# A change to a kernel

A Trainium2 kernel in raw Bass. Each change is traced through the code before it is run; then its result is given, and at the end why.

## The inputs

From the reference program:

~~~python
D_MODEL = 2048
BATCH = 1
SEQ = 256
DEPTH = 1
GRID_W = 64
CTX_LEN = 256
D_MIX = D_MODEL
HEAD_DIM = 128
D_ATTN = D_MIX // 2
N_Q_HEADS = D_ATTN // HEAD_DIM
N_KV_HEADS = 2
Q_PER_KV = N_Q_HEADS // N_KV_HEADS
D_KV = N_KV_HEADS * HEAD_DIM
WINDOW = 128
BLOCK = 128
D_GMLP = D_MIX // 4
N_GMLP_HEADS = D_GMLP // HEAD_DIM
GMLP_CHUNK = 128
D_CONV = D_MIX - D_ATTN - D_GMLP
CONV_WIDTH = 31
Q_END = D_ATTN
K_END = Q_END + D_KV
V_END = K_END + D_KV
G_END = V_END + 2 * D_GMLP
D_IN = G_END + 2 * D_CONV
N_EXPERTS = 16
N_EXPERT_GROUPS = 4
EXPERTS_PER_GROUP = N_EXPERTS // N_EXPERT_GROUPS
TOP_K = 2
D_EXPERT = 1024
ROPE_THETA = 10000.0
EPS = 1e-6
NEG_INF = -1e30
kernel_name = 'hybrid_parallel_heads_dit_block'
_drawn_inputs = setup_inputs
def setup_inputs(seed: int = 0) -> dict:
    key = jax.random.key(seed)
    ks = jax.random.split(key, 26)
    f32 = jnp.float32
    D = D_MODEL
    def nrm(k, shape, s):
        return jax.random.normal(k, shape, f32) * s
    return {
        'x': nrm(ks[0], (BATCH, SEQ, D), 1.0),
        'c': nrm(ks[1], (BATCH, D), 1.0),
        'ctx': nrm(ks[2], (BATCH, CTX_LEN, D), 1.0),
        'c_ctx': nrm(ks[3], (D,), 1.0),
        'w_mod': nrm(ks[4], (DEPTH, D, 6 * D), 0.5 * D ** -0.5),
        'b_mod': nrm(ks[5], (DEPTH, 6 * D), 0.02),
        'norm_mix_g': 1.0 + nrm(ks[6], (DEPTH, D), 0.02),
        'norm_ffn_g': 1.0 + nrm(ks[7], (DEPTH, D), 0.02),
        'w_in': nrm(ks[8], (DEPTH, D, D_IN), D ** -0.5),
        'w_out': nrm(ks[9], (DEPTH, D_MIX, D), D_MIX ** -0.5),
        'q_norm_g': 1.0 + nrm(ks[10], (DEPTH, HEAD_DIM), 0.02),
        'k_norm_g': 1.0 + nrm(ks[11], (DEPTH, HEAD_DIM), 0.02),
        'attn_sink': nrm(ks[12], (DEPTH, N_Q_HEADS), 0.5),
        'gmlp_ln_g': 1.0 + nrm(ks[13], (DEPTH, D_GMLP), 0.02),
        'gmlp_ln_b': nrm(ks[14], (DEPTH, D_GMLP), 0.02),
        'gmlp_w_s': nrm(ks[15], (DEPTH, N_GMLP_HEADS, GMLP_CHUNK, GMLP_CHUNK), GMLP_CHUNK ** -0.5),
        'gmlp_b_s': 1.0 + nrm(ks[16], (DEPTH, N_GMLP_HEADS, GMLP_CHUNK), 0.02),
        'conv_w': nrm(ks[17], (DEPTH, CONV_WIDTH, D_CONV), CONV_WIDTH ** -0.5),
        'conv_b': nrm(ks[18], (DEPTH, D_CONV), 0.02),
        'conv_ln_g': 1.0 + nrm(ks[19], (DEPTH, D_CONV), 0.02),
        'conv_ln_b': nrm(ks[20], (DEPTH, D_CONV), 0.02),
        'w_router': nrm(ks[21], (D, N_EXPERTS), D ** -0.5),
        'router_bias': nrm(ks[22], (N_EXPERTS,), 0.01),
        'w_gate': nrm(ks[23], (DEPTH, N_EXPERTS, D, D_EXPERT), D ** -0.5),
        'w_up': nrm(ks[24], (DEPTH, N_EXPERTS, D, D_EXPERT), D ** -0.5),
        'w_down': nrm(ks[25], (DEPTH, N_EXPERTS, D_EXPERT, D), D_EXPERT ** -0.5),
    }
def setup_inputs(seed=0):
    import zlib
    import numpy as np
    out = dict(_drawn_inputs(seed))
    spreads = {}
    factors = {'norm_mix_g': 5.218,
     'q_norm_g': 24.207,
     'k_norm_g': 25.789,
     'attn_sink': 8.0,
     'gmlp_ln_g': 33.024,
     'gmlp_ln_b': 34.322,
     'gmlp_b_s': 32.171,
     'conv_b': 64.0,
     'conv_ln_g': 200.0,
     'conv_ln_b': 64.0,
     'norm_ffn_g': 8.0,
     'router_bias': 7.804}
    for name, (base, spread) in spreads.items():
        noise = np.random.default_rng([zlib.crc32(name.encode()), seed]).standard_normal(out[name].shape)
        drawn = base * np.exp(spread * noise) if base else spread * noise
        out[name] = __import__('jax').numpy.asarray(drawn.astype(out[name].dtype))
    for name, factor in factors.items():
        out[name] = (out[name] * factor).astype(out[name].dtype)
    return out
~~~

## The kernel

This version passes the check below. Parts that the changes do not touch are left out, as marked.

~~~python
from contextlib import ExitStack
import numpy as np
import concourse.bass as bass
from concourse import mybir
F32 = mybir.dt.float32
I32 = mybir.dt.int32
ALU = mybir.AluOpType
ACT = mybir.ActivationFunctionType
AX = mybir.AxisListType
P = 128
D = 2048
KT = D // P
SEQ = 256
TT = SEQ // P
HD = 128
NH, NKV = 8, 2
GRID_W = 64
CW = 31
PAD = CW // 2
NE, NG, EPG = 16, 4, 4
FE = 1024
EPS = 1e-6
BIG = 1e30
N = 512
SLOTS = 8
PRE_SLOTS = 6
HALF = D // 2
FIRST = 20
HALF_SLOTS = 4
CH = 2048
BASE, REST = 64, 32
BLK = BASE + REST
NBLK = -(-SEQ // BLK)
CAND = NBLK * NE
JOBS = NE + (2 * SEQ - NE) // BLK + 1
JCH = 24
GROUPS = [("a", 2560), ("g", 3072), ("q0", 0), ("kv", 1024), ("q1", 512), ("v", 2048), ("u", 1536)]
A_, G_, Q0_, KV_, Q1_, V_, U_ = range(7)
def make_schedule():
    seq = [("mod", 0, 0, c) for c in range(4)] + [("tok", 0)]
    seq += [("mod", 0, 1, 0), ("mod", 0, 1, 1), ("tok", 1), ("mod", 0, 1, 2), ("mod", 0, 1, 3),
            ("ext", 0, 0), ("tok", 2), ("ext", 0, 1), ("tok", 3)]
    for b in range(4):
        mods = [("mod", b + 1, p, c) for p in range(2) for c in range(4)] if b < 3 else []
        win = [[("win", g, 4 * b + i) for i in range(4)] for g in (A_, G_, Q0_)]
        seq += mods[0:3] + win[0]
        seq += mods[3:6] + win[1][0:2] + [("ext", b + 1, 0)] * (b < 3) + win[1][2:4]
        seq += mods[6:8] + win[2][0:2] + [("ext", b + 1, 1)] * (b < 3) + win[2][2:4]
    after = {
        (KV_, 3): [("convsum",), ("qT", 0)], (Q1_, 0): [("convsq",), ("half", 0)], (Q1_, 1): [("kT",)], (V_, 2): [("qT", 1)],
    }
    halves = {1: 1, 4: 2, 7: 3}
    hpos = 0
    for g in range(KV_, 7):
        for c in range(4):
            busy = (g, c) >= (Q1_, 3) and hpos < NH
            seq += [("win", g, 4 * c + i) for i in range(3)]
            if busy:
                seq.append(("head", hpos, 1))
            seq.append(("win", g, 4 * c + 3))
            seq += after.get((g, c), [])
            if busy:
                seq.append(("head", hpos, 2))
                hpos += 1
            if (g, c) >= (Q1_, 2) and hpos < NH:
                seq.append(("head", hpos, 0))
                if hpos in halves:
                    seq.append(("half", halves[hpos]))
    seq += [("spatial",), ("bcast", 0), ("bcast", 1)]
    gate = [("gate", k) for k in range(KT)]
    after = {(0, 0): [("bcast", 2), ("bcast", 3)], (0, 1): [("gated",)], (1, 1): [("half", 4)],
             (2, 1): gate[0:1], (2, 2): gate[1:2], (2, 3): gate[2:3], (3, 0): [("half", 5)] + gate[3:5],
             (3, 1): [("shift",), ("logits", 0)] + gate[5:7], (3, 2): [("logits", 1)] + gate[7:9],
             (3, 3): [("shift_rows",), ("logits", 2)] + gate[9:11]}
    for g in range(4):
        for c in range(4):
            seq.append(("wout", g, c))
            if g and c == 0:
                seq.append(("hT", g - 1))
            seq += after.get((g, c), [])
    seq += [("hT", 3)] + gate[11:12] + [("logits", 3)] + gate[12:15] + [("route", 1)] + gate[15:16]
    return seq + [("route", 2), ("route", 3)]
SCHEDULE = make_schedule()
CHUNK_STEPS = [s for s in SCHEDULE if s[0] in ("mod", "wout", "gate") or (s[0] == "win" and s[2] % 4 == 0)]
NPRE = len(CHUNK_STEPS)
NUMBER = {s: n for n, s in enumerate(CHUNK_STEPS)}
def constants():
    p = np.arange(P)[:, None]
# ... lines 89 to 92 left out
    col = np.tile(np.arange(GRID_W, dtype=f), rows)
# ... lines 94 to 123 left out
CONST_AT, ALL_COLS, _ = constants()
CONST_COLS = CONST_AT["cos"][0]
def build(nc, x, c, ctx, c_ctx, w_mod, b_mod, norm_mix_g, norm_ffn_g, w_in, w_out, q_norm_g, k_norm_g,
          attn_sink, gmlp_ln_g, gmlp_ln_b, gmlp_w_s, gmlp_b_s, conv_w, conv_b, conv_ln_g, conv_ln_b,
          w_router, router_bias, w_gate, w_up, w_down, consts, out):
    with ExitStack() as stack:
        def sb(name, shape, dt=F32):
            return stack.enter_context(nc.sbuf_tensor(name, shape, dt))
        def sem(name):
            return stack.enter_context(nc.semaphore(name))
# ... lines 134 to 138 left out
        halves = sb("halves", [P, 2, HALF])
        modrow = sb("modrow", [P, 2, N])
# ... lines 141 to 151 left out
        w_sT = sb("w_sT", [P, 4, P])
# ... lines 153 to 171 left out
        def k_(name):
            at, n = CONST_AT[name]
            if at >= CONST_COLS:
                return heads[:, at - CONST_COLS:at - CONST_COLS + n]
            return const[:, at:at + n]
        ident, ones = k_("ident"), k_("ones")
# ... lines 178 to 182 left out
        def part(buf, at, n):
            return buf[:, at:at + n]
# ... lines 185 to 187 left out
        hT = [part(bufA, 0, 512), part(nT_all, tail + 3840, 256)]
# ... lines 189 to 192 left out
        w_s = work[:, 0:N].rearrange("p (h q) -> p h q", h=4)
        conv_rows = work[0:CW + 1, N:2 * N]
# ... lines 195 to 213 left out
        ps = stack.enter_context(nc.psum_tensor("ps", [P, 8, N], F32))
        Z = [ps[:, i, :] for i in range(4)]
        S = [ps[:, 4, :], ps[:, 5, :]]
        C = [ps[:, 2, :], ps[:, 3, :]]
        T, M = ps[:, 6, :], ps[:, 7, :]
# ... lines 219 to 221 left out
        rows_in, const_in, tok_in, ctx_in, setup_in, misc_in, wr_in = (sem(s) for s in (
            "rows_in", "const_in", "tok_in", "ctx_in", "setup_in", "misc_in", "wr_in"))
        half_in = [sem(f"half_in{i}") for i in range(HALF_SLOTS)]
        bias_in, half_zero = sem("bias_in"), sem("half_zero")
        half_step, half_done, half_saved = sem("half_step"), sem("half_done"), sem("half_saved")
        shift_done = sem("shift_done")
        gate_done, gate_saved = sem("gate_done"), sem("gate_saved")
# ... lines 229 to 234 left out
        setupT_done, wsT_saved, convc_saved = sem("setupT_done"), sem("wsT_saved"), sem("convc_saved")
# ... lines 236 to 249 left out
        gelu_v, v_ready, spatial_done, mixed_saved, gelu_u, gated, gatedT_done, gatedT_saved = (
            sem(s) for s in ("gelu_v", "v_ready", "spatial_done", "mixed_saved", "gelu_u", "gated",
                             "gatedT_done", "gatedT_saved"))
        bcast_done, bcast_saved = sem("bcast_done"), sem("bcast_saved")
# ... lines 254 to 260 left out
        oh_ready, gathered, xg_ready, silu_saved, hidden_ready = (sem(s) for s in (
            "oh_ready", "gathered", "xg_ready", "silu_saved", "hidden_ready"))
# ... lines 263 to 265 left out
        dve_step, spread_saved = sem("dve_step"), sem("spread_saved")
        def save_outputs(eng, copy, odd, wide):
            for q in (odd, 2 + odd):
                if wide:
                    copy(outs[BASE:BLK, q * N:(q + 1) * N], Db[1][REST * q:REST * (q + 1), :])
                copy(outs[0:BASE, q * N:(q + 1) * N], Db[0][BASE * (q // 2):BASE * (q // 2 + 1), odd, :]) \
                    .then_inc(o_dve if odd else o_act, 1)
        block = stack.enter_context(nc.Block())
        def place(n):
            return (n - NPRE) % PRE_SLOTS
        def job_place(i):
            return (i + PRE_SLOTS) % SLOTS
        def slot(n):
            return ring[:, place(n), :]
        def used_chunk(n):
            return PRE_SLOTS + n + 1
        def used(g):
            return used_chunk(NUMBER["win", g, 12])
        def used_out(g):
            return used_chunk(NUMBER["wout", g, 3])
        def used_job(i):
            return used_chunk(NPRE + i)
        dve_count = [0]
        def link(ins):
            dve_count[0] += 1
            ins.then_inc(dve_step, 1)
            nc.vector.wait_ge(dve_step, dve_count[0])
        @block.sync
        def _(sp):
# ... lines 295 to 297 left out
            sp.dma_start(rows[76:108, :], b_mod[:, 0:2 * D].rearrange("o (k p) -> (o k) p", p=P)).then_inc(rows_in, 16)
            sp.dma_start(conv_rows[0:CW, :], conv_w).then_inc(setup_in, 16)
            sp.dma_start(conv_rows[CW:CW + 1, :], conv_b).then_inc(setup_in, 16)
            sp.dma_start(w_s, gmlp_w_s.rearrange("h p q -> p h q")).then_inc(setup_in, 16)
            for n, (kind, *at) in enumerate(CHUNK_STEPS):
                sp.wait_ge(slot_free, n + 1)
# ... lines 304 to 341 left out
        def _(pool):
            pool.memset(silu_c[:], 0.0).then_inc(zeroed, 1)
            pool.memset(yT[:], 0.0).then_inc(zeroed, 1)
            pool.memset(small[:, 63:64], 0.0).then_inc(slot_free, PRE_SLOTS)
            pool.memset(small[:, 61:62], 0.0).then_inc(summed, 4)
            pool.dma_start(heads[:, 0:ALL_COLS - CONST_COLS], consts[:, CONST_COLS:ALL_COLS]).then_inc(misc_in, 16)
            for dst, v in ((qk_gain[:, 0, :], q_norm_g), (qk_gain[:, 1, :], k_norm_g), (sink[:], attn_sink)):
                pool.dma_start(dst, v.broadcast_to([P, v.shape[1]])).then_inc(misc_in, 16)
            for b in range(4):
                pool.wait_ge(scale_done, b + 1)
                for k in range(4 * b, 4 * b + 4):
                    pool.tensor_scalar(nT[:, k, SEQ:2 * SEQ], nT[:, k, SEQ:2 * SEQ], scale_mix[:, k, 1:2],
                                       modcol[:, 0, k, 1:2], ALU.mult, ALU.add).then_inc(nC_ready, 1)
            for dst, v in ((rbias[:], router_bias), (gm_gb[:, 0, :], gmlp_ln_g), (gm_gb[:, 1, :], gmlp_ln_b)):
                pool.dma_start(dst, v.broadcast_to([P, v.shape[1]])).then_inc(wr_in, 16)
            pool.dma_start(wr[:], w_router.rearrange("(k p) e -> p k e", p=P)).then_inc(wr_in, 16)
            def start_half(i):
                pool.wait_ge(half_free, i + 1)
                pool.memset(halves[:, i % 2, :], 0.0).then_inc(half_zero, 1)
                pool.wait_ge(half_zero, i + 1)
                col = 2 * D + i * HALF
                pool.dma_start(halves[0:1, i % 2, :], b_mod[:, col:col + HALF]).then_inc(bias_in, 16)
            def load_rows(m):
                if m % KT == 0:
                    start_half(m // KT)
                pool.wait_ge(half_step, m + 1)
                col = 2 * D + m // KT * HALF
                pool.dma_start(half_slots[:, m % HALF_SLOTS, :], w_mod[m % KT * P:(m % KT + 1) * P, col:col + HALF]) \
                    .then_inc(half_in[m % HALF_SLOTS], 16)
            pool.memset(small[:, 60:61], 0.0).then_inc(half_free, 2)
            pool.memset(small[:, 59:60], 0.0).then_inc(half_step, HALF_SLOTS)
            for m in range(HALF_SLOTS):
                load_rows(m)
            for m in range(FIRST):
                if m % KT == 0:
                    pool.wait_ge(bias_in, 16 * (m // KT + 1))
                pool.wait_ge(half_scaled, m + 1)
                total = halves[:, m // KT % 2, :]
                pool.tensor_tensor(total, total, half_slots[:, m % HALF_SLOTS, :], ALU.add).then_inc(half_step, 1)
                pool.wait_ge(half_step, HALF_SLOTS + m + 1)
                load_rows(m + HALF_SLOTS)
            for m in range(FIRST + HALF_SLOTS, 5 * KT):
                load_rows(m)
            pool.wait_ge(slot_free, used(U_))
            pool.memset(nT_all[:, 0:TT * D], 0.0).then_inc(y_zeroed, 1)
            for m in range(5 * KT, 6 * KT):
                load_rows(m)
            for i in (6, 7):
                start_half(i)
        @block.tensor
        def _(pe):
            pe.wait_ge(const_in, 16)
            pe.wait_ge(rows_in, 16 * 8)
            pe.transpose(S[0][:, 0:108], rows[:], ident[0:108, 0:108]).then_inc(rowsT_done, 1)
            pe.wait_ge(setup_in, 16 * 3)
            for q in range(4):
                pe.transpose(S[1][:, q * 32:q * 32 + 32], conv_rows[:, q * P:(q + 1) * P], ident[0:32, 0:32])
            for h in range(4):
                mm = pe.transpose(T[:, h * P:(h + 1) * P], w_s[:, h, :], ident)
            mm.then_inc(setupT_done, 1)
            pe.wait_ge(silu_done, 1)
            for step in SCHEDULE:
                kind = step[0]
                n = NUMBER.get(step if kind != "win" else (kind, step[1], step[2] // 4 * 4))
                if n is not None:
                    pe.wait_ge(landed[place(n)], 16 * len(range(n, -1, -PRE_SLOTS)))
                if kind == "mod":
                    b, p, c4 = step[1:]
                    if c4 == 0:
                        if b:
                            pe.wait_ge(modcol_saved, 2 * b + p - 1)
                        elif p:
                            pe.wait_ge(wsT_saved, 1)
                    for i in range(4):
                        mm = pe.matmul((T if p else M)[32 * i:32 * i + 32, :], silu_c[:, 4 * c4 + i, :],
# ... lines 417 to 419 left out
                    b, p = step[1:]
                    pe.wait_ge(row_saved, 2 * b + p + 1)
                    for q in range(4):
                        mm = pe.matmul((T if p else M)[:, 2 * q:2 * q + 2], modrow[:, p, q * P:(q + 1) * P],
                                       k_("sel"), start=True, stop=True)
                    mm.then_inc(ext_done, 1)
                elif kind == "tok":
                    t = step[1]
                    pe.wait_ge(scaled, t + 1)
                    for q in range(4):
                        if t >= 1:
                            pe.wait_ge(tokT_act if q % 2 else tokT_dve, 2 * (t - 1) + q // 2 + 1)
                        for i in range(4):
# ... lines 433 to 435 left out
                elif kind == "half":
                    i = step[1]
                    pe.wait_ge(half_step, HALF_SLOTS + KT * (i + 1))
                    if i == 0:
                        pe.wait_ge(modcol_saved, 8)
                    else:
                        pe.wait_ge(half_saved, i)
                    if i == 4:
                        pe.wait_ge(bcast_saved, 4)
                    if i < 2:
                        for r in range(2):
                            b = 2 * (i % 2) + r
                            mm = pe.matmul(M[32 * b:32 * b + 32, :], ones[:, 0:32],
                                           halves[:, i % 2, r * N:(r + 1) * N], start=True, stop=True)
# ... lines 450 to 454 left out
                elif kind == "gate":
# ... lines 456 to 460 left out
                    if k == KT - 1:
                        pe.wait_ge(bias_in, 16 * 8)
                        for i in range(4):
                            mm = pe.matmul(C[1][32 * i:32 * i + 32, :], ones[:, 0:32],
                                           halves[:, i // 2, (i % 2) * N:(i % 2 + 1) * N], start=False, stop=True)
                        mm.then_inc(gate_done, 1)
                elif kind == "bcast":
                    i = step[1]
                    if i == 0:
                        pe.wait_ge(half_saved, 4)
                    else:
                        pe.wait_ge(bcast_saved, i)
                    pe.matmul(M, k_("spread")[:, i * P:(i + 1) * P], modrow[:, 0, :], start=True, stop=True) \
                        .then_inc(bcast_done, 1)
                elif kind == "win":
                    g, k = step[1:]
# ... lines 477 to 583 left out
                elif kind == "gated":
                    pe.wait_ge(gated, 1)
                    for t in range(TT):
                        for h in range(4):
# ... lines 588 to 634 left out
                elif kind == "logits":
                    g = step[1]
                    pe.wait_ge(hT_saved, g + 1)
                    pe.wait_ge(half_saved, 6)
                    for k in range(4 * g, 4 * g + 4):
                        for t in range(TT):
# ... lines 641 to 645 left out
                elif kind == "route":
# ... lines 647 to 669 left out
                    else:
# ... lines 671 to 678 left out
                        pe.matmul(Z[0][0:1, 256 + JOBS:256 + 2 * JOBS], vcol[:, 2:3], onehot_j[:],
                                  start=True, stop=True).then_inc(table_done, 1)
            def gather(half):
                for k in range(8 * half, 8 * half + 8):
                    for t in range(TT):
                        mm = pe.matmul(Xb[:, k // 4, (k % 4) * BLK:(k % 4 + 1) * BLK],
                                       tokens[:, t, k * P:(k + 1) * P], oh_in[:, t, :],
                                       start=(t == 0), stop=(t == TT - 1))
                mm.then_inc(gathered, 1)
            def experts(j, wide):
                def arrived(i):
                    at = job_place(i)
                    before = sum(place(n) == at for n in range(NPRE))
                    pe.wait_ge(landed[at], j * (16 * JCH // SLOTS) + 16 * (before + i // SLOTS + 1))
                    return ring[:, at, :]
                pe.wait_ge(xg_ready, j + 1)
                for m, out_b in ((0, Gb), (1, Ub)):
                    for i in range(8):
                        w = arrived(8 * m + i).rearrange("p (k f) -> p k f", k=2)
                        for kk in range(2):
                            k = 2 * i + kk
                            for f in range(2):
                                mm = pe.matmul(out_b[0][BASE * f:BASE * (f + 1), :], xg[:, k, 0:BASE],
                                               w[:, kk, f * N:(f + 1) * N], start=(k == 0), stop=(k == KT - 1))
# ... lines 703 to 721 left out
                for i in range(8):
# ... lines 723 to 731 left out
                    mm.then_inc(slot_free, 1)
                pe.wait_ge(xg_ready, j + 2)
                rows_used = BLK if wide else BASE
                for t in range(TT):
# ... lines 736 to 749 left out
            for i in range(4):
                if i == 0:
                    pe.wait_ge(gate_saved, 1)
                elif i > 1:
                    pe.wait_ge(bcast_saved, 3 + i)
                pe.matmul(C[i % 2], k_("spread")[:, i * P:(i + 1) * P], modrow[:, 0, :], start=True, stop=True) \
                    .then_inc(bcast_done, 1)
            pe.wait_ge(bcast_saved, 8)
            with pe.Fori(0, jobs) as j:
                wide = pe.value_load(n_i[0:1, bass.ds(j + JOBS, 1)], min_val=0, max_val=1)
                with pe.If(wide):
                    experts(j, True)
                with pe.Else():
                    experts(j, False)
        @block.scalar
        def _(act):
# ... lines 766 to 769 left out
                act.dma_start(tokens[:, t, :], (x if t < TT else ctx)[(t % TT) * P:(t % TT + 1) * P, :]) \
                    .then_inc(tok_in if t < TT else ctx_in, 16)
            act.wait_ge(zeroed, 1)
            act.wait_ge(rowsT_done, 1)
            act.activation(silu_c[:, :, 0:2], S[0][:, 0:32].rearrange("p (r k) -> p k r", r=2), ACT.Silu) \
                .then_inc(silu_done, 1)
            act.wait_ge(setupT_done, 1)
            copy(w_sT[:].rearrange("p h q -> p (h q)"), T).then_inc(wsT_saved, 1)
            for t in range(2 * TT):
                if t % TT == 0:
                    act.wait_ge(ctx_in if t else tok_in, 16 * TT)
                nowhere = ring[:, PRE_SLOTS + t % TT, :] if t >= TT else nT_all[:, t * D:(t + 1) * D]
                act.activation(nowhere, tokens[:, t, :], ACT.Square,
                               accum_out=ss[:, t:t + 1]).then_inc(sumsq_done, 1)
            def save_tokT(t):
                for q in (1, 3):
                    act.wait_ge(tokT_done, 4 * t + q + 1)
                    copy(nT[:, 4 * q:4 * q + 4, t * P:(t + 1) * P], Z[q].rearrange("p (k t) -> p k t", k=4)) \
                        .then_inc(tokT_act, 1)
            def save_rows(b, p):
                act.wait_ge(slot_free, used_chunk(NUMBER["mod", b, p, 3]))
                copy(modrow[:, p, :], T if p else M).then_inc(row_saved, 1)
            save_rows(0, 0)
            save_tokT(0)
# ... lines 794 to 801 left out
            act.wait_ge(slot_free, used(A_))
            copy(bufA[:], ps[:, 0:2, :]).then_inc(a_saved, 1)
            act.wait_ge(slot_free, used(G_))
            act.activation(bufB[:], ps[:, 2:4, :], ACT.Sigmoid).then_inc(g_saved, 1)
            def squares(idx, bank):
                if idx:
                    act.wait_ge(rope_done, idx)
                act.activation(work[:].rearrange("p (t n) -> p t n", t=TT), ps[:, bank:bank + 2, :], ACT.Square) \
                    .then_inc(sq_saved, 1)
            def save_half(i):
                act.wait_ge(half_free, i + 3)
                if i < 2:
                    at = 64 * (i % 2)
                    copy(modrow[at:at + 64, 0, :], M[at:at + 64, :]).then_inc(half_saved, 1)
                else:
                    at = 8 * (i % 2)
                    copy(modcol[:, 2 + i // 2, at:at + 8, 0], M[:, 0:8]).then_inc(half_saved, 1)
            act.wait_ge(slot_free, used(Q0_))
            act.wait_ge(setupT_done, 1)
            squares(0, 4)
            for m in range(FIRST):
# ... lines 823 to 825 left out
            def save_qT(g):
                act.wait_ge(headT_done, 3 if g else 1)
                for t in range(TT):
                    last = copy(qT[:, 4 * g:4 * g + 4, t * P:(t + 1) * P], S[t].rearrange("p (h t) -> p h t", h=4))
                last.then_inc(headT_saved, 1)
# ... lines 831 to 834 left out
            act.activation(w4, ps[:, 0:4, 0:SEQ], ACT.Square).then_inc(sq_saved, 1)
            copy(vtok[:, 0:2], ps[:, 0:2, SEQ:N]).then_inc(v_saved, 1)
            copy(vtok[:, 2:4], ps[:, 2:4, SEQ:N]).then_inc(v_saved, 1)
            act.wait_ge(centred, 1)
            act.activation(bufA[:], bufB[:], ACT.Square).then_inc(csq_saved, 1)
            save_half(0)
            act.wait_ge(headT_done, 2)
            copy(kT[:, :, 0:SEQ], C[0].rearrange("p (h t) -> p h t", h=NKV))
            copy(kT[:, :, SEQ:N], C[1].rearrange("p (h t) -> p h t", h=NKV)).then_inc(headT_saved, 1)
            act.wait_ge(cnorm, 1)
            for q in range(4):
# ... lines 846 to 848 left out
            def exps(h):
                act.wait_ge(neg_max, h + 1)
                if h:
                    act.wait_ge(pT_done, 2 * h)
                for t in range(TT):
                    act.activation(probs[:, t, :], C[t], ACT.Exp, bias=small[:, 2 + t:3 + t], scale=HD ** -0.5,
                                   accum_out=small[:, 4 + t:5 + t]).then_inc(exp_done, 1)
                for t in range(TT):
                    act.activation(small[:, 6 + t:7 + t], sink[:, h:h + 1], ACT.Exp, bias=small[:, 2 + t:3 + t]) \
                        .then_inc(exp_done, 1)
            def save_pT(h):
                if h:
                    act.wait_ge(pv_done, h)
                for t in range(TT):
                    act.wait_ge(pT_done, 2 * h + t + 1)
                    copy(probsT[:, :, t * P:(t + 1) * P], (C[0] if t else T).rearrange("p (k t) -> p k t", k=4)) \
                        .then_inc(pT1_saved if t else pT0_saved, 1)
            def save_pv(h):
                act.wait_ge(pv_done, h + 1)
                copy(mixT[:, h, :], C[1][:, 0:SEQ]).then_inc(pv_saved, 1)
            for h in range(NH):
                exps(h)
                if h == 1:
                    act.wait_ge(slot_free, used(Q1_))
                    squares(2, 4)
                if h == 3:
                    save_qT(1)
                if h == 5:
                    act.wait_ge(slot_free, used(V_))
                    act.activation(bufA[:], ps[:, 0:2, :], ACT.Gelu_apprx_tanh).then_inc(gelu_v, 1)
                if h in (1, 4, 7):
                    save_half(h // 3 + 1)
                save_pT(h)
                save_pv(h)
            act.wait_ge(slot_free, used(U_))
            act.activation(bufB[:], ps[:, 4:6, :], ACT.Gelu_apprx_tanh).then_inc(gelu_u, 1)
            for i in range(4):
                act.wait_ge(bcast_done, i + 1)
                copy(gate_b[:, i * N:(i + 1) * N], M).then_inc(bcast_saved, 1)
            act.wait_ge(gatedT_done, 1)
            for t in range(TT):
                last = copy(mixT[:, 8:12, t * P:(t + 1) * P], (C[0] if t else T).rearrange("p (h t) -> p h t", h=4))
            last.then_inc(gatedT_saved, 1)
            for g in range(4):
                act.wait_ge(h_ready, g + 1)
                if g:
                    act.wait_ge(hsq_done, 2 * g)
                for t in range(TT):
                    act.activation(probs[:, t, :], tokens[:, t, g * N:(g + 1) * N], ACT.Square,
                                   accum_out=hsq[:, t, g:g + 1]).then_inc(hsq_done, 1)
# ... lines 899 to 907 left out
            jobs = act.value_load(n_i[0:1, 2 * JOBS:2 * JOBS + 1], min_val=1, max_val=JOBS - 1)
            def save_tokens(half):
                for k in range(8 * half, 8 * half + 8):
                    last = act.activation(xg[:, k, :], Xb[:, k // 4, (k % 4) * BLK:(k % 4 + 1) * BLK], ACT.Identity,
                                          bias=modcol[:, 3, k, 0:1], scale=scale_ffn[:, k:k + 1])
                return last
            def job_evac(j, wide):
# ... lines 915 to 922 left out
                act.wait_ge(gathered, j * 2 + 3)
                save_tokens(0)
                act.wait_ge(gathered, j * 2 + 4)
                save_tokens(1).then_inc(xg_ready, 1)
                act.wait_ge(slot_free, j * JCH + used_job(23))
                save_outputs(act, copy, 0, wide)
            act.wait_ge(gathered, 2)
            save_tokens(0)
            save_tokens(1).then_inc(xg_ready, 1)
            act.wait_ge(gate_done, 1)
            copy(modrow[:, 0, :], C[1]).then_inc(gate_saved, 1)
            for i in range(4):
                act.wait_ge(bcast_done, 5 + i)
                copy(gate_b[:, i * N:(i + 1) * N], C[i % 2]).then_inc(bcast_saved, 1)
            with act.Fori(0, jobs) as j:
                wide = act.value_load(n_i[0:1, bass.ds(j + JOBS, 1)], min_val=0, max_val=1)
                with act.If(wide):
                    job_evac(j, True)
                with act.Else():
                    job_evac(j, False)
        @block.vector
        def _(dve):
            tt, ts, stt = nc.vector.tensor_tensor, nc.vector.tensor_scalar, nc.vector.scalar_tensor_tensor
            def rsqrt(y, v, tmp):
                link(ts(y.bitcast(I32), v.bitcast(I32), 1, None, ALU.logical_shift_right))
                link(ts(y.bitcast(I32), y.bitcast(I32), -1.0, float(0x5F3759DF), ALU.mult, ALU.add))
                for _ in range(3):
                    link(tt(tmp, y, y, ALU.mult))
                    link(tt(tmp, tmp, v, ALU.mult))
                    link(ts(tmp, tmp, -0.5, 1.5, ALU.mult, ALU.add))
                    link(tt(y, y, tmp, ALU.mult))
            def save_tokT(t):
                for q in (0, 2):
                    dve.wait_ge(tokT_done, 4 * t + q + 1)
                    nc.vector.tensor_copy(nT[:, 4 * q:4 * q + 4, t * P:(t + 1) * P],
                                          Z[q].rearrange("p (k t) -> p k t", k=4)).then_inc(tokT_dve, 1)
            def save_modcol(b, p):
                at = slice(4 * b, 4 * b + 4)
                dve.wait_ge(ext_done, 2 * b + p + 1)
                tt(modcol[:, p, at], (T if p else M)[:, 0:8].rearrange("p (k r) -> p k r", r=2),
                   b_mix[:, p, at].unsqueeze(2).broadcast_to([P, 4, 2]), ALU.add).then_inc(modcol_saved, 1)
            half_count = [FIRST]
            def sum_rows(n):
                for m in range(half_count[0], half_count[0] + n):
                    if m % KT == 0:
                        dve.wait_ge(bias_in, 16 * (m // KT + 1))
                    dve.wait_ge(half_in[m % HALF_SLOTS], 16 * (m // HALF_SLOTS + 1))
                    dve.wait_ge(half_step, HALF_SLOTS + m)
                    total = halves[:, m // KT % 2, :]
                    stt(total, half_slots[:, m % HALF_SLOTS, :], silu_c[:, m % KT, 0:1], total, ALU.mult, ALU.add) \
                        .then_inc(half_step, 1)
                half_count[0] += n
            dve.wait_ge(silu_done, 1)
            nc.vector.tensor_copy(cols[:], S[0][:, 32:108]).then_inc(cols_saved, 1)
            dve.wait_ge(setupT_done, 1)
            nc.vector.tensor_copy(conv_cols[:], S[1][:, 0:P].rearrange("p (q n) -> p q n", q=4)) \
                .then_inc(convc_saved, 1)
# ... lines 980 to 1017 left out
            def head_norm(idx):
                dve.wait_ge(sq_saved, idx + 1)
                link(nc.vector.tensor_reduce(ss[:], work[:].rearrange("p (h d) -> p h d", h=8), AX.X, ALU.add))
                link(ts(ss[:], ss[:], 1.0 / HD, EPS, ALU.mult, ALU.add))
                rsqrt(stat[:], ss[:], small[:, 8:16])
            def rotate(z, at, n_heads, table, t):
                shape = [P, n_heads, 64]
                zh = z.rearrange("p (h d) -> p h d", d=HD)
                o = heads[:, at:at + n_heads * HD].rearrange("p (h d) -> p h d", d=HD)
                w = work[:, at:at + n_heads * HD].rearrange("p (h d) -> p h d", d=HD)
                last = tt(o, zh, rope[:, table, t:t + 1, :].broadcast_to([P, n_heads, HD]), ALU.mult)
                for a, b in ((0, 64), (64, 0)):
                    last = tt(w[:, :, a:a + 64], zh[:, :, b:b + 64],
                              rope[:, table + 1, t:t + 1, a:a + 64].broadcast_to(shape), ALU.mult)
                return last
            def finish_heads(n):
                link(tt(heads[:, 0:n], heads[:, 0:n], work[:, 0:n], ALU.add))
                tt(heads[:].rearrange("p (h d) -> p h d", d=HD), heads[:].rearrange("p (h d) -> p h d", d=HD),
                   stat[:].unsqueeze(2).broadcast_to([P, 8, HD]), ALU.mult).then_inc(rope_done, 1)
            def rotate_q(idx, bank):
                if idx:
                    dve.wait_ge(headT_done, idx)
                for t in range(TT):
                    last = rotate(ps[:, bank + t, :], t * N, 4, 0, t)
                    if t == 0:
                        link(last)
                last.then_inc(qk_read, 1)
                dve.wait_ge(qk_read, idx + 1)
                finish_heads(1024)
# ... lines 1047 to 1080 left out
            dve.wait_ge(qk_read, 2)
            finish_heads(N)
            dve.wait_ge(csq_done, 1)
            link(ts(bc[:, 0, :], T[:, SEQ:N], 1.0 / N, EPS, ALU.mult, ALU.add))
            rsqrt(bc[:, 1, :], bc[:, 0, :], bc[:, 2, :])
            tt(acc, acc, bc[:, 1:2, :].broadcast_to([P, 4, SEQ]), ALU.mult).then_inc(cnorm, 1)
            sum_rows(6)
            for h in range(NH):
                dve.wait_ge(score_done, h + 1)
                link(nc.vector.tensor_reduce(small[:, 0:2], ps[:, 2:4, :], AX.X, ALU.max))
                ts(small[:, 2:4], small[:, 0:2], -(HD ** -0.5), neg_sink[:, h:h + 1], ALU.mult, ALU.min) \
                    .then_inc(neg_max, 1)
                sum_rows(2)
# ... lines 1094 to 1122 left out
                          b_s.unsqueeze(2).broadcast_to([P, 4, HD]), ALU.add)
            last.then_inc(mixed_saved, 1)
            dve.wait_ge(mixed_saved, 1)
            dve.wait_ge(gelu_u, 1)
            tt(bufB[:], bufB[:], bufA[:], ALU.mult).then_inc(gated, 1)
            for g in range(4):
                sum_rows((12, 10, 4, 0)[g])
                if g == 0:
                    dve.wait_ge(bcast_saved, 4)
                if g == 3:
                    dve.wait_ge(half_saved, 6)
                    link(stt(scale_ffn[:], modcol[:, 4, :, 0], 1.0, ffn_g, ALU.add, ALU.mult))
                    tt(wr_scaled[:], wr[:], scale_ffn[:].unsqueeze(2).broadcast_to([P, KT, NE]), ALU.mult) \
# ... lines 1136 to 1160 left out
            def g8(i):
                return rt[:, i].rearrange("p t e -> p (t e)")[:, 0:16].rearrange("p (g a) -> p g a", a=2)
            def g1(i):
                return rt[:, i].rearrange("p t e -> p (t e)")[:, 0:8]
# ... lines 1165 to 1172 left out
            def first_max(values, numbers, n, mx, eq, low, hot):
                shape = [P, TT, n]
                link(nc.vector.tensor_reduce(mx, values, AX.X, ALU.max))
                link(tt(eq, values, mx.unsqueeze(2).broadcast_to(shape), ALU.is_equal))
                link(tt(eq, eq, numbers.unsqueeze(1).broadcast_to(shape), ALU.mult))
                link(nc.vector.tensor_reduce(low, eq, AX.X, ALU.min))
                link(tt(hot, numbers.unsqueeze(1).broadcast_to(shape), low.unsqueeze(2).broadcast_to(shape),
                        ALU.is_equal))
# ... lines 1181 to 1231 left out
            def gather_matrix(j):
                for t in range(TT):
                    last = ts(oh_in[:, t, :], k_("slots"), job[:, 0, t, bass.ds(j, 1)], rs_tok[:, t:t + 1],
                              ALU.is_equal, ALU.mult)
                last.then_inc(oh_ready, 1)
            def spread_matrix(j):
                for t in range(TT):
                    last = ts(oh_out[:, t, :], k_("slots"), job[:, 0, t, bass.ds(j, 1)],
                              job[:, 1, t, bass.ds(j, 1)], ALU.is_equal, ALU.mult)
                return last
            def hidden_product(j, wide):
                dve.wait_ge(silu_saved, j + 1)
                dve.wait_ge(slot_free, j * JCH + used_job(15))
                for i in range(1 + wide):
                    last = tt(hidden[i], silu_g[i], Ub[i], ALU.mult)
                last.then_inc(hidden_ready, 1)
                dve.wait_ge(ehT_done, j + 1)
                nc.vector.tensor_copy(spread_T[0:BLK].rearrange("p t n -> p (t n)"), Ub[0][0:BLK, 0:SEQ]) \
                    .then_inc(spread_saved, 1)
                dve.wait_ge(slot_free, j * JCH + used_job(23))
                save_outputs(dve, nc.vector.tensor_copy, 1, wide)
# ... lines 1253 to 1278 left out
INPUTS = ["x", "c", "ctx", "c_ctx", "w_mod", "b_mod", "norm_mix_g", "norm_ffn_g", "w_in", "w_out",
          "q_norm_g", "k_norm_g", "attn_sink", "gmlp_ln_g", "gmlp_ln_b", "gmlp_w_s", "gmlp_b_s", "conv_w",
          "conv_b", "conv_ln_g", "conv_ln_b", "w_router", "router_bias", "w_gate", "w_up", "w_down"]
SHAPES = {"x": (SEQ, D), "ctx": (SEQ, D), "c": (16, P), "c_ctx": (16, P), "norm_mix_g": (16, P),
# ... lines 1283 to 1288 left out
def kernel(**inputs):
# ... lines 1290 to 1293 left out
    for name in INPUTS:
        a = np.ascontiguousarray(inputs[name]).reshape(SHAPES[name])
        arrays[name + "_dram"] = a
        args.append(nc.dram_tensor(name + "_dram", a.shape, F32, kind="ExternalInput").ap())
# ... lines 1298 to 1300 left out
    args.append(nc.dram_tensor("tables_dram", table.shape, F32, kind="ExternalInput").ap())
    out = nc.dram_tensor("out_dram", (SEQ, D), F32, kind="ExternalOutput").ap()
# ... lines 1303 to 1306 left out
~~~

## The check

Each version is built for the chip and then run in the instruction-level simulator with its race detector on. The run must end, and the outputs must be finite and agree with the reference within bounds. A version can fail by a data race, a semaphore race, a deadlock, NaN or inf, wrong values, a read of memory that it has not written, or a refusal by the build. The simulator fills memory that was never written with NaN and refuses most reads of bytes that still belong to an earlier tile. The race detector takes semaphore waits and drains, with what follows from them, as order. Queue order serves between TensorE's matmuls and transposes, except in the row-tile case below; on another engine it does not order a compute instruction's write after an earlier compute instruction's read, whatever the distance. It also counts as data races, when nothing orders them, two engines on one PSUM bank and 32-partition quadrant, reads included; two matmuls from different row tiles of one tiling mode into one bank and quadrant; and two Pool instructions in which different Q7 cores both read or both write the same 16 partitions, the cores being counted from each operand's start partition. A wait on an engine's compute instruction covers its earlier compute instructions. Most reads of SBUF or PSUM bytes last written under another tensor's name are refused, padding included.

## Change 1, to the kernel above

~~~diff
--- before.py
+++ after.py
@@ -25,7 +25,7 @@
 SLOTS = 8
 PRE_SLOTS = 6
 HALF = D // 2
-FIRST = 20
+FIRST = 14
 HALF_SLOTS = 4
 CH = 2048
 BASE, REST = 64, 32
@@ -37,7 +37,7 @@
 GROUPS = [("a", 2560), ("g", 3072), ("q0", 0), ("kv", 1024), ("q1", 512), ("v", 2048), ("u", 1536)]
 A_, G_, Q0_, KV_, Q1_, V_, U_ = range(7)
 def make_schedule():
-    seq = [("mod", 0, 0, c) for c in range(4)] + [("tok", 0)]
+    seq = [("mod", 0, 0, c) for c in range(4)] + [("setup",), ("tok", 0)]
     seq += [("mod", 0, 1, 0), ("mod", 0, 1, 1), ("tok", 1), ("mod", 0, 1, 2), ("mod", 0, 1, 3),
             ("ext", 0, 0), ("tok", 2), ("ext", 0, 1), ("tok", 3)]
     for b in range(4):
@@ -49,7 +49,7 @@
     after = {
         (KV_, 3): [("convsum",), ("qT", 0)], (Q1_, 0): [("convsq",), ("half", 0)], (Q1_, 1): [("kT",)], (V_, 2): [("qT", 1)],
     }
-    halves = {1: 1, 4: 2, 7: 3}
+    halves = {1: 1, 4: 2}
     hpos = 0
     for g in range(KV_, 7):
         for c in range(4):
@@ -68,18 +68,17 @@
                     seq.append(("half", halves[hpos]))
     seq += [("spatial",), ("bcast", 0), ("bcast", 1)]
     gate = [("gate", k) for k in range(KT)]
-    after = {(0, 0): [("bcast", 2), ("bcast", 3)], (0, 1): [("gated",)], (1, 1): [("half", 4)],
-             (2, 1): gate[0:1], (2, 2): gate[1:2], (2, 3): gate[2:3], (3, 0): [("half", 5)] + gate[3:5],
-             (3, 1): [("shift",), ("logits", 0)] + gate[5:7], (3, 2): [("logits", 1)] + gate[7:9],
-             (3, 3): [("shift_rows",), ("logits", 2)] + gate[9:11]}
+    after = {(0, 0): [("bcast", 2), ("bcast", 3)], (0, 1): [("gated",), ("half", 3)], (1, 1): [("half", 4)],
+             (3, 0): [("half", 5)] + gate[0:2], (3, 1): [("shift",), ("logits", 0)] + gate[2:4],
+             (3, 2): [("logits", 1)] + gate[4:6], (3, 3): [("shift_rows",), ("logits", 2)] + gate[6:8]}
     for g in range(4):
         for c in range(4):
             seq.append(("wout", g, c))
             if g and c == 0:
                 seq.append(("hT", g - 1))
             seq += after.get((g, c), [])
-    seq += [("hT", 3)] + gate[11:12] + [("logits", 3)] + gate[12:15] + [("route", 1)] + gate[15:16]
-    return seq + [("route", 2), ("route", 3)]
+    seq += [("hT", 3)] + gate[8:9] + [("logits", 3)] + gate[9:13] + [("route", 1)] + gate[13:14]
+    return seq + [("route", 2)] + gate[14:15] + [("route", 3)] + gate[15:16]
 SCHEDULE = make_schedule()
 CHUNK_STEPS = [s for s in SCHEDULE if s[0] in ("mod", "wout", "gate") or (s[0] == "win" and s[2] % 4 == 0)]
 NPRE = len(CHUNK_STEPS)
@@ -373,10 +372,10 @@
             for m in range(HALF_SLOTS):
                 load_rows(m)
             for m in range(FIRST):
-                if m % KT == 0:
-                    pool.wait_ge(bias_in, 16 * (m // KT + 1))
+                if m == 0:
+                    pool.wait_ge(bias_in, 16)
                 pool.wait_ge(half_scaled, m + 1)
-                total = halves[:, m // KT % 2, :]
+                total = halves[:, 0, :]
                 pool.tensor_tensor(total, total, half_slots[:, m % HALF_SLOTS, :], ALU.add).then_inc(half_step, 1)
                 pool.wait_ge(half_step, HALF_SLOTS + m + 1)
                 load_rows(m + HALF_SLOTS)
@@ -393,12 +392,6 @@
             pe.wait_ge(const_in, 16)
             pe.wait_ge(rows_in, 16 * 8)
             pe.transpose(S[0][:, 0:108], rows[:], ident[0:108, 0:108]).then_inc(rowsT_done, 1)
-            pe.wait_ge(setup_in, 16 * 3)
-            for q in range(4):
-                pe.transpose(S[1][:, q * 32:q * 32 + 32], conv_rows[:, q * P:(q + 1) * P], ident[0:32, 0:32])
-            for h in range(4):
-                mm = pe.transpose(T[:, h * P:(h + 1) * P], w_s[:, h, :], ident)
-            mm.then_inc(setupT_done, 1)
             pe.wait_ge(silu_done, 1)
             for step in SCHEDULE:
                 kind = step[0]
@@ -423,6 +416,13 @@
                         mm = pe.matmul((T if p else M)[:, 2 * q:2 * q + 2], modrow[:, p, q * P:(q + 1) * P],
                                        k_("sel"), start=True, stop=True)
                     mm.then_inc(ext_done, 1)
+                elif kind == "setup":
+                    pe.wait_ge(setup_in, 16 * 3)
+                    for q in range(4):
+                        pe.transpose(S[1][:, q * 32:q * 32 + 32], conv_rows[:, q * P:(q + 1) * P], ident[0:32, 0:32])
+                    for h in range(4):
+                        mm = pe.transpose(T[:, h * P:(h + 1) * P], w_s[:, h, :], ident)
+                    mm.then_inc(setupT_done, 1)
                 elif kind == "tok":
                     t = step[1]
                     pe.wait_ge(scaled, t + 1)
@@ -440,7 +440,7 @@
                         pe.wait_ge(modcol_saved, 8)
                     else:
                         pe.wait_ge(half_saved, i)
-                    if i == 4:
+                    if i == 3:
                         pe.wait_ge(bcast_saved, 4)
                     if i < 2:
                         for r in range(2):
@@ -467,7 +467,7 @@
                 elif kind == "bcast":
                     i = step[1]
                     if i == 0:
-                        pe.wait_ge(half_saved, 4)
+                        pe.wait_ge(half_saved, 3)
                     else:
                         pe.wait_ge(bcast_saved, i)
                     pe.matmul(M, k_("spread")[:, i * P:(i + 1) * P], modrow[:, 0, :], start=True, stop=True) \
@@ -693,6 +693,8 @@
                     return ring[:, at, :]
                 pe.wait_ge(xg_ready, j + 1)
                 for m, out_b in ((0, Gb), (1, Ub)):
+                    if m == 1:
+                        pe.wait_ge(bcast_saved, 8)
                     for i in range(8):
                         w = arrived(8 * m + i).rearrange("p (k f) -> p k f", k=2)
                         for kk in range(2):
@@ -754,7 +756,6 @@
                     pe.wait_ge(bcast_saved, 3 + i)
                 pe.matmul(C[i % 2], k_("spread")[:, i * P:(i + 1) * P], modrow[:, 0, :], start=True, stop=True) \
                     .then_inc(bcast_done, 1)
-            pe.wait_ge(bcast_saved, 8)
             with pe.Fori(0, jobs) as j:
                 wide = pe.value_load(n_i[0:1, bass.ds(j + JOBS, 1)], min_val=0, max_val=1)
                 with pe.If(wide):
@@ -773,9 +774,10 @@
             act.wait_ge(rowsT_done, 1)
             act.activation(silu_c[:, :, 0:2], S[0][:, 0:32].rearrange("p (r k) -> p k r", r=2), ACT.Silu) \
                 .then_inc(silu_done, 1)
-            act.wait_ge(setupT_done, 1)
-            copy(w_sT[:].rearrange("p h q -> p (h q)"), T).then_inc(wsT_saved, 1)
             for t in range(2 * TT):
+                if t == TT:
+                    act.wait_ge(setupT_done, 1)
+                    copy(w_sT[:].rearrange("p h q -> p (h q)"), T).then_inc(wsT_saved, 1)
                 if t % TT == 0:
                     act.wait_ge(ctx_in if t else tok_in, 16 * TT)
                 nowhere = ring[:, PRE_SLOTS + t % TT, :] if t >= TT else nT_all[:, t * D:(t + 1) * D]
@@ -876,7 +878,7 @@
                 if h == 5:
                     act.wait_ge(slot_free, used(V_))
                     act.activation(bufA[:], ps[:, 0:2, :], ACT.Gelu_apprx_tanh).then_inc(gelu_v, 1)
-                if h in (1, 4, 7):
+                if h in (1, 4):
                     save_half(h // 3 + 1)
                 save_pT(h)
                 save_pv(h)
@@ -889,6 +891,7 @@
             for t in range(TT):
                 last = copy(mixT[:, 8:12, t * P:(t + 1) * P], (C[0] if t else T).rearrange("p (h t) -> p h t", h=4))
             last.then_inc(gatedT_saved, 1)
+            save_half(3)
             for g in range(4):
                 act.wait_ge(h_ready, g + 1)
                 if g:
@@ -926,14 +929,18 @@
                 save_tokens(1).then_inc(xg_ready, 1)
                 act.wait_ge(slot_free, j * JCH + used_job(23))
                 save_outputs(act, copy, 0, wide)
+            act.wait_ge(gate_done, 1)
+            copy(modrow[:, 0, :], C[1]).then_inc(gate_saved, 1)
             act.wait_ge(gathered, 2)
             save_tokens(0)
-            save_tokens(1).then_inc(xg_ready, 1)
-            act.wait_ge(gate_done, 1)
-            copy(modrow[:, 0, :], C[1]).then_inc(gate_saved, 1)
-            for i in range(4):
+            def save_gate(i):
                 act.wait_ge(bcast_done, 5 + i)
                 copy(gate_b[:, i * N:(i + 1) * N], C[i % 2]).then_inc(bcast_saved, 1)
+            save_gate(0)
+            save_gate(1)
+            save_tokens(1).then_inc(xg_ready, 1)
+            save_gate(2)
+            save_gate(3)
             with act.Fori(0, jobs) as j:
                 wide = act.value_load(n_i[0:1, bass.ds(j + JOBS, 1)], min_val=0, max_val=1)
                 with act.If(wide):
@@ -1084,7 +1091,7 @@
             link(ts(bc[:, 0, :], T[:, SEQ:N], 1.0 / N, EPS, ALU.mult, ALU.add))
             rsqrt(bc[:, 1, :], bc[:, 0, :], bc[:, 2, :])
             tt(acc, acc, bc[:, 1:2, :].broadcast_to([P, 4, SEQ]), ALU.mult).then_inc(cnorm, 1)
-            sum_rows(6)
+            sum_rows(10)
             for h in range(NH):
                 dve.wait_ge(score_done, h + 1)
                 link(nc.vector.tensor_reduce(small[:, 0:2], ps[:, 2:4, :], AX.X, ALU.max))
@@ -1126,7 +1133,7 @@
             dve.wait_ge(gelu_u, 1)
             tt(bufB[:], bufB[:], bufA[:], ALU.mult).then_inc(gated, 1)
             for g in range(4):
-                sum_rows((12, 10, 4, 0)[g])
+                sum_rows((12, 10, 6, 0)[g])
                 if g == 0:
                     dve.wait_ge(bcast_saved, 4)
                 if g == 3:
~~~

### Trace

1. The hunks, in order.
- `FIRST` goes from 20 to 14: Pool and ACT handle rows 0..13, and DVE starts at row 14 (`halves`, `half_slots`, `half_step`).
- A `("setup",)` step follows the first four mod steps (banks 5 and 6, `work`, `setupT_done`).
- Half 3 leaves head 7 for the slot after `("gated",)` (bank 7, `half_saved`).
- Gate steps move later (bank 3, ring slots).
- Pool waits for bias only at m == 0 and always uses `halves[:, 0, :]`.
- The PE setup block becomes a branch.
- The `bcast_saved` 4 wait moves from half 4 to half 3, and bcast 0 waits for `half_saved` 3.
- `bcast_saved` 8 moves inside `experts`, before the Ub matmuls.
- The ACT copy of `w_sT` moves to t == TT.
- ACT `save_half(3)` follows `gatedT_saved`.
- The ACT gate save is reordered around `save_tokens`.
- DVE row counts become 10 and (12, 10, 6, 0).

2. Row totals. Printed DVE counts before: 6 + 8·2 + 26 = 48, with FIRST 20 giving 68. The six halves hold 96 rows, so left-out calls supply 28. Now: 14 + 10 + 16 + 28 = 68, plus 28 left out = 96. The total agrees.

3. Is the handover at row 14 ordered? DVE waits `half_step` ≥ 4 + 14 = 18, which is the initial 4 plus Pool's 14 adds, so `total` in buffer 0 is complete. It waits `half_in[2]` ≥ 16·4, the fourth load into slot 2. Row 14 needs no ACT scaling, since `stt` multiplies by `silu_c`. Bias 0 was awaited by Pool before row 0. Row 16 has m % KT == 0 and waits `bias_in` ≥ 32. Pool's loop ends at m = 13 with `load_rows(17)`. Row 16's `start_half(1)` runs at m = 12 against the initial `half_free` 2. Then `load_rows(18)` waits `half_step` ≥ 19, so row 14 has been consumed from slot 2. Pool never reaches row 16, so the constant buffer index 0 is right.

4. Can half 0 now hang? PE waits `half_step` ≥ 20, and rows 14 and 15 come from DVE. The schedule puts `("convsq",)` before `("half", 0)`, so `csq_done` does not need half 0. ACT's `csq_saved` precedes `save_half(0)`. DVE then writes `cnorm` and runs `sum_rows(10)`, by whose end rows 14 and 15 are in, which releases PE. No cycle is present.

5. Halves 1 and 2. The printed counts, Pool's rows included, give 24 rows before head 0, where they formerly gave 26. Half 1 needs 32 after head 1's scores, and half 2 needs 48 after head 4's. The printed 2 per head is not enough alone; lines 1094 to 1122 are left out. The old half 3 at head 7 needed 64 rows. Spreading the 28 left-out rows over the heads at 3 each gives 24 + 10 = 34 after head 1 and 24 + 25 = 49 after head 4. Those rows' exact place is unseen, and nothing printed shows a wait there on later PE work.

6. Half 3. It needs 64 rows; the count before the g loop is 68 if the left-out rows all lie before it. PE waits `half_saved` 3 and `bcast_saved` 4, so ACT has finished reading bank 7 for bcast 3. ACT runs four bcast copies, the gatedT copy, then `save_half(3)`, which waits `half_free` ≥ 6. PE executes `gated`, then half 3. The orders match. Is bcast 0 safe with `half_saved` 3? That count covers halves 0 and 1, which fill `modrow`, and the read of bank 7 for half 2. Half 3 is no longer due by then. Closed.

7. Rows 80 and up. `start_half(5)` waits `half_free` ≥ 6, given by half 3. DVE g = 0 takes rows 68..79 and needs no row 80. Half 4 at (1, 1) waits for 80 rows: exactly 68 + 12. g = 1 takes 80..89, and half 3 at (0, 1) is already released. g = 2 takes 90..95 before half 5 at (3, 0) needs 96. `start_half(6)` needs half 4 and `start_half(7)` needs half 5; both precede gate 15, which waits `bias_in` 128.

8. Setup. Mod (0, 0, ·) writes only bank 7 and setup writes banks 5 and 6. The next writer of T, mod (0, 1, 0), waits `wsT_saved` 1. ACT does x squares at t = 0, 1, waits `setupT_done`, then copies. The first squares write `nT_all`, while `w_s` and `conv_rows` live in `work`; later `squares` on `work` follow the ACT wait. DVE waits `setupT_done` before conv_cols. PE setup needs `setup_in`, landed chunks and the `silu_done` that ACT gives before its own wait on `setupT_done`, so ACT and DVE waiting on it make no cycle. Tok 0 waits `scaled` afterwards. The key `("setup",)` is absent from `NUMBER`, so no ring wait or count applies.

9. Gate moves. There are still 16 gates: 0..1, 2..3, 4..5, 6..7, 8, 9..12, 13, 14, 15. `NUMBER`, `used_out` and SP's loop derive from the same list. Does an intervening route step write bank 3 during accumulation? Formerly ACT read C[1] only after `gathered` 2, later than routes 2 and 3 and the gathers, and bank 3 had to survive them. So those steps cannot touch it.

10. ACT tail. `gate_done` comes from gate 15, before the gathers, so waiting for it first blocks nothing. `modrow` half 0 was last read by bcasts 0..3, and ACT has seen `bcast_done` 4. PE's C[0] write at i = 0 waits `gate_saved`; the C[1] write at i = 1 is covered by the same wait, since the read of C[1] is that copy. Could C[0] lose its order against DVE's route reads? The gathers need `oh_in`, and PE issues them before the bcast loop if the left-out lines hold them there; the PE stream then carries the DVE order. i = 2 waits 5 and frees C[0]; i = 3 waits 6 and frees C[1]. ACT's `save_gate(0)` and `(1)` need bcasts 4 and 5, neither of which waits for `xg_ready`. `save_gate(2)` and `(3)` need no expert work. No deadlock.

11. The moved wait in `experts`. During Gb matmuls ACT may still read C[0] and C[1], banks 2 and 3, for `save_gate(2)` and `(3)`. Is Gb in those banks? The definitions of Gb and Ub are left out. The new wait stands before Ub, which fits Ub on banks 2 and 3 and Gb elsewhere. The Trainium skill's PSUM page makes a shared bank and quadrant a collision between any two engines, so this would be the failing place if Gb overlapped; no printed line shows that. In later jobs the wait for 8 is already true and nothing lowers the semaphore.

12. Weighing. The hand counts meet exactly (80 at half 4, 96 at half 5), and each shifted read keeps a wait. The riskiest new access is the Gb matmul beside ACT's last gate reads, whose bank placement is unseen; the printed closing line is `pe.wait_ge(bcast_saved, 8)` at m == 1 for Ub. Next is the row supply for half 1. No printed line gives a failure, so the forecast is a pass.

Verdict before the run: it passes the check (chance of passing: 79 in 100).

### Result

The version passed the check.

## Why change 1 passed

A near version deadlocked:

~~~text
DeadlockException: Deadlock detected!
simulate(): machine quiescent with 13 timeline(s) still parked — deadlock:
  The program has branches, so an instruction said to be still to come may never run.
  Core 0: PE is stuck at I-1933 (EventSemaphore, just before kernel.py:452): half_step (Sem113) is 94 and must be >= 100. Everything found on this core that adds to it has run; DVE I-4215 (TensorScalarPtr, kernel.py:978) is the last in program order.
  Core 0: PL is stuck at I-708 (DMACopy, kernel.py:368): half_step (Sem113) is 94 and must be >= 95. Everything found on this core that adds to it has run; DVE I-4215 (TensorScalarPtr, kernel.py:978) is the last in program order.
[cut]
~~~

From that version to this one (the hunks that bear on the fault; 6 others are left out):

~~~diff
--- before.py
+++ after.py
@@ -1091,5 +1092,5 @@
             rsqrt(bc[:, 1, :], bc[:, 0, :], bc[:, 2, :])
             tt(acc, acc, bc[:, 1:2, :].broadcast_to([P, 4, SEQ]), ALU.mult).then_inc(cnorm, 1)
-            sum_rows(6)
+            sum_rows(10)
             for h in range(NH):
                 dve.wait_ge(score_done, h + 1)
@@ -1133,5 +1134,5 @@
             tt(bufB[:], bufB[:], bufA[:], ALU.mult).then_inc(gated, 1)
             for g in range(4):
-                sum_rows((12, 10, 4, 0)[g])
+                sum_rows((12, 10, 6, 0)[g])
                 if g == 0:
                     dve.wait_ge(bcast_saved, 4)
~~~

Lowering `FIRST` from 20 to 14 hands six rows from Pool to DVE, and the code's own counts decide the case. The six halves need 96 rows, and `half_step` starts at 4. So half 5 waits for 4 + 16·6 = 100.

In the near version the printed counts give 14 + 6 + 16 + 26 = 62 rows. Its message stops at 94, which is 90 rows, so the left-out calls supply 28. DVE has no more `sum_rows` work. PE waits for 100, and Pool waits for 95 before loading row 94 into the slot that row 90 never vacated.

This version adds four rows with `sum_rows(10)` and two with `(12, 10, 6, 0)`. That gives 14 + 10 + 16 + 28 + 28 = 96, and half 5 is released. Before the change the 20 Pool rows made the same 96.

At the handover, DVE row 14 waits for `half_step` 18, which includes all 14 Pool adds. Row 16 waits for its own bias.

The later half 3 stays ordered in bank 7 by `if i == 3: pe.wait_ge(bcast_saved, 4)`. `bcast` 0 needs only halves 0 to 2. Half 3 alone in its old place, with corrected counts, is not run.

The trace in hindsight. The forecast was right. Steps 2 and 7 decided it: 68 + 28 = 96 rows, with 80 reached for half 4 and 96 for half 5. Step 2 inferred the 28 left-out rows from the old total, and the near run confirms it: 94 − 4 − 62 = 28. Step 5 guessed how those rows are spread over the heads, and steps 6 and 7 assumed that all come before the `g` loop; the pass shows that the supply does not deadlock, without giving the spread. Step 10's gather order and step 11's placement of `Gb` rested on left-out lines. The pass settles both for the simulator's race detector, not for a chip. Step 9 inferred that bank 3 survives the route steps from the old order, and the pass agrees.

To carry over. When a fixed count of accumulation rows moves from one engine to another, add up both engines' rows against the last semaphore threshold, and check the running total at each intermediate consumer. Where calls are left out, the passing version's total gives their sum but not their places.
